# A change to a kernel

A Trainium2 kernel in Tile for eight cores. Each change is traced through the code before it is run; then its result is given, and at the end why.

## The inputs

From the reference program:

~~~python
D_MODEL = 1024
BATCH = 1
SEQ = 512
DEPTH = 2
N_MIXERS = 2
N_NSA_LAYERS = (DEPTH + N_MIXERS - 1) // N_MIXERS
N_DIFF_LAYERS = DEPTH // N_MIXERS
REL_BUCKETS = 32
REL_MAX_DIST = 128
N_BIAS_MAPS = 16
NSA_HEADS = 16
NSA_GROUPS = 4
NSA_HPG = NSA_HEADS // NSA_GROUPS
NSA_HEAD_DIM = D_MODEL // NSA_HEADS
NSA_WIDTH = NSA_HEADS * NSA_HEAD_DIM
NSA_KV = NSA_GROUPS * NSA_HEAD_DIM
CMP_BLOCK = 32
CMP_STRIDE = 16
CMP_HIDDEN = 2 * NSA_HEAD_DIM
SEL_BLOCK = 64
SEL_TOPK = 8
WINDOW = 512
NSA_QBLOCK = 64
NSA_SPLIT_SIZES = [NSA_WIDTH] + [NSA_KV] * 6 + [3 * NSA_HEADS, NSA_WIDTH]
NSA_IN = sum(NSA_SPLIT_SIZES)
DIFF_HEADS = 8
DIFF_HALF = D_MODEL // (2 * DIFF_HEADS)
DIFF_VDIM = 2 * DIFF_HALF
DIFF_WIDTH = DIFF_HEADS * DIFF_VDIM
DIFF_IN = 4 * DIFF_WIDTH
DIFF_QBLOCK = 128
NEG = -1e30
BIG = 1e9
EPS = 1e-6
kernel_name = "hybrid_nsa_diffattn_sandwich"
_drawn_inputs = setup_float32
def setup_float32(seed: int = 0) -> dict:
    key = jax.random.key(0)
    ks = jax.random.split(key, 20)
    nrm = jax.random.normal
    f32 = jnp.float32
    A, Bn = N_NSA_LAYERS, N_DIFF_LAYERS
    ld = CMP_BLOCK * NSA_HEAD_DIM
    return {
        "x": nrm(ks[0], (BATCH, SEQ, D_MODEL), f32),
        "rel_bias_table": 0.3 * nrm(ks[1], (REL_BUCKETS, N_BIAS_MAPS), f32),
        "norm_pre": 1.0 + 0.05 * nrm(ks[2], (DEPTH, D_MODEL), f32),
        "norm_post": 1.0 + 0.05 * nrm(ks[3], (DEPTH, D_MODEL), f32),
        "nsa_w_in": nrm(ks[4], (A, D_MODEL, NSA_IN), f32) * D_MODEL ** -0.5,
        "nsa_cmp_pe_k": 0.5 * nrm(ks[5], (A, CMP_BLOCK, NSA_HEAD_DIM), f32),
        "nsa_cmp_w1_k": nrm(ks[6], (A, ld, CMP_HIDDEN), f32) * ld ** -0.5,
        "nsa_cmp_w2_k": nrm(ks[7], (A, CMP_HIDDEN, NSA_HEAD_DIM), f32) * CMP_HIDDEN ** -0.5,
        "nsa_cmp_pe_v": 0.5 * nrm(ks[8], (A, CMP_BLOCK, NSA_HEAD_DIM), f32),
        "nsa_cmp_w1_v": nrm(ks[9], (A, ld, CMP_HIDDEN), f32) * ld ** -0.5,
        "nsa_cmp_w2_v": nrm(ks[10], (A, CMP_HIDDEN, NSA_HEAD_DIM), f32) * CMP_HIDDEN ** -0.5,
        "nsa_w_out": nrm(ks[11], (A, NSA_WIDTH, D_MODEL), f32) * NSA_WIDTH ** -0.5,
        "diff_w_in": nrm(ks[12], (Bn, D_MODEL, DIFF_IN), f32) * D_MODEL ** -0.5,
        "diff_lambda_q1": 0.1 * nrm(ks[13], (Bn, DIFF_HALF), f32),
        "diff_lambda_k1": 0.1 * nrm(ks[14], (Bn, DIFF_HALF), f32),
        "diff_lambda_q2": 0.1 * nrm(ks[15], (Bn, DIFF_HALF), f32),
        "diff_lambda_k2": 0.1 * nrm(ks[16], (Bn, DIFF_HALF), f32),
        "diff_subln": 1.0 + 0.05 * nrm(ks[17], (Bn, DIFF_WIDTH), f32),
        "diff_w_out": nrm(ks[18], (Bn, DIFF_WIDTH, D_MODEL), f32) * DIFF_WIDTH ** -0.5,
    }
def setup_float32(seed=0):
    import zlib
    import numpy as np
    out = dict(_drawn_inputs(seed))
    spreads = {}
    factors = {'diff_lambda_k1': 2.86, 'diff_lambda_k2': 3.076}
    for name, (base, spread) in spreads.items():
        noise = np.random.default_rng([zlib.crc32(name.encode()), seed]).standard_normal(out[name].shape)
        drawn = base * np.exp(spread * noise) if base else spread * noise
        out[name] = __import__('jax').numpy.asarray(drawn.astype(out[name].dtype))
    for name, factor in factors.items():
        out[name] = (out[name] * factor).astype(out[name].dtype)
    return out
def setup_inputs():
    return {k: jnp.asarray(v).astype(jnp.bfloat16) for k, v in setup_float32(0).items()}
~~~

## The kernel

This version passes the check below.

~~~python
import math
import numpy as np
import ml_dtypes
from concourse import mybir
import concourse.bass as bass
BF = mybir.dt.bfloat16
F32 = mybir.dt.float32
AF = mybir.ActivationFunctionType
OP = mybir.AluOpType
AX = mybir.AxisListType
RG = [list(range(8))]
MESH = ("core_a", "core_b", "hbm")
EPS = 1e-6
NEG = -1e30
LAMBDA_INIT = 0.8 - 0.6 * math.exp(-0.3)
NJ = 1040
J0 = 32
WX = 872
XNEAR = 225
def input_shard_spec():
    return {"rel_bias_table": (None, MESH)}
def _rel_bucket(n):
    n = np.maximum(n, 0)
    nf = np.maximum(n, 1).astype(np.float32)
    large = 16 + (np.log(nf / np.float32(16)) / np.float32(math.log(8.0)) * np.float32(16)).astype(np.int32)
    return np.where(n < 16, n, np.minimum(large, 31))
def _consts():
    dist = 512 - np.arange(NJ)
    onehot = np.zeros((33, NJ), np.float32)
    for j, d in enumerate(dist):
        onehot[32 if d < 0 else int(_rel_bucket(np.array(d))), j] = 1.0
    rev = np.zeros((128, 2, 128), np.float32)
    for p in range(128):
        for hh in range(2):
            rev[p, hh, 127 - (hh * 64 + p % 64)] = 1.0
    ident = np.eye(128, dtype=np.float32)
    m = np.arange(128)
    quad = (m[:, None] % 32 == m[None, :] % 32).astype(np.float32)
    blk = np.zeros((128, 4), np.float32)
    for p in range(128):
        if p % 32 != 31:
            blk[p, p // 32] = 1.0
    anyc = np.ones((128, 1), np.float32)
    anyc[:31, 0] = 0.0
    onehot[31, :] -= 1.0
    f = np.concatenate([quad, blk, anyc], axis=1)
    b = np.concatenate([rev.reshape(128, 256), ident], axis=1).astype(ml_dtypes.bfloat16)
    return onehot.astype(ml_dtypes.bfloat16), b, f
def kernel(tc, ins, outs):
    nc = tc.nc
    V, A, G, PE = nc.vector, nc.scalar, nc.gpsimd, nc.tensor
    onehot_np, cb_np, cf_np = _consts()
    onehot_d = nc.inline_tensor(onehot_np, name="c_onehot")
    cb_d = nc.inline_tensor(cb_np, name="c_bf")
    cf_d = nc.inline_tensor(cf_np, name="c_f32")
    rv_d = nc.dram_tensor("rv_scratch", [2, NJ], BF)
    x = ins["x"][0]
    w_in = ins["nsa_w_in"][0].rearrange("(k p) c -> p k c", p=128)
    dw_in = ins["diff_w_in"][0].rearrange("(k p) c -> p k c", p=128)
    with tc.sbuf_pool(name="sb", bufs=1) as sb, \
         tc.psum_pool(name="p_s", bufs=4) as p_s, \
         tc.psum_pool(name="p_m", bufs=2) as p_m, \
         tc.psum_pool(name="p_o", bufs=2) as p_o, \
         tc.manual_schedule(engines={mybir.EngineType.PE}):
        def T(shape, dt, name):
            return sb.tile(shape, dt, name=name)
        def MM(shape, name, dt=F32):
            return p_m.tile(shape, dt, name=name, tag="mm")
        def SS(shape, name, dt=F32):
            return p_s.tile(shape, dt, name=name, tag="ss")
        def OO(shape, name):
            return p_o.tile(shape, F32, name=name, tag="oo")
        warm = T([128, 512], BF, "warm")
        V.memset(warm[:], 0.0)
        ones = T([128, 128], BF, "ones")
        V.memset(ones[:], 1.0)
        mhalf = T([128, 4], F32, "mhalf")
        V.memset(mhalf[:], -0.5)
        tab = T([33, 2], BF, "tab")
        V.memset(tab[32:33, :], NEG)
        Vn = T([128, 4, 128], BF, "Vn")
        V2 = T([128, 4, 128], BF, "V2")
        hs = T([128, 2, 32], F32, "hs")
        V.memset(hs[:], 0.0)
        Pc = T([128, 2, 4, 32], BF, "Pc")
        V.memset(Pc[:], 0.0)
        gp8 = T([8, 128], BF, "gp8")
        oneh = T([33, NJ], BF, "oneh")
        cb = T([128, 384], BF, "cb")
        cf = T([128, 133], F32, "cf")
        xn = T([128, 4, 1024], BF, "xn")
        W1 = T([128, 8, 646], BF, "W1")
        A.dma_start(out=tab[0:32, :], in_=ins["rel_bias_table"][:, :])
        A.dma_start(out=oneh[:], in_=onehot_d[:, :])
        A.dma_start(out=gp8[:], in_=ins["norm_pre"][0].rearrange("(k p) -> k p", p=128))
        nc.sync.dma_start(out=cb[:], in_=cb_d[:, :])
        for t in range(4):
            nc.sync.dma_start(out=xn[:, t, :], in_=x[128 * t:128 * t + 128, :])
        pid = nc.partition_id()
        grp = pid // 2
        w_kv = w_in[:, :, 1024:2560].rearrange("p k (s c) -> p k s c", s=6)
        def load_kv(dst, first, step):
            for i in range(2):
                nc.sync.dma_start(out=W1[:, :, dst + 64 * i:dst + 64 * i + 64], in_=w_kv[:, :, first + i * step, bass.ds(grp * 64, 64)])
        nc.sync.dma_start(out=W1[:, :, 0:128], in_=w_in[:, :, bass.ds(pid * 128, 128)])
        load_kv(256, 2, 2)
        load_kv(384, 3, 2)
        nc.sync.dma_start(out=W1[:, :, 512:640], in_=w_in[:, :, bass.ds(pid * 128 + 2608, 128)])
        nc.sync.dma_start(out=W1[:, :, 640:646], in_=w_in[:, :, bass.ds(pid * 6 + 2560, 6)])
        load_kv(128, 0, 1)
        rev = cb[:, 0:256].rearrange("p (a b) -> p a b", a=2)
        ident = cb[:, 256:384]
        quad = cf[:, 0:128]
        blk = cf[:, 128:132]
        anyc = cf[:, 132:133]
        def heat(n, tile, width):
            for _ in range(n):
                PE.matmul(tile[:, 0:width], lhsT=warm[:, 0:128], rhs=warm[:, 0:width], start=True, stop=True, skip_group_check=True)
        pb = [MM([128, 512], "pb0"), MM([128, 512], "pb1"), OO([128, 512], "pb2")]
        heat(4, pb[0], 512)
        rv = T([2, NJ], BF, "rv")
        WT = T([128, 2, WX], BF, "WT")
        for i, (a, b) in enumerate(((0, 512), (512, 1024), (1024, NJ))):
            PE.matmul(pb[i][0:2, 0:b - a], lhsT=tab[:, :], rhs=oneh[:, a:b], start=True, stop=True, skip_group_check=True)
            if i == 1:
                A.activation(rv[:, a:b], pb[i][0:2, 0:b - a], AF.Copy)
            else:
                V.tensor_copy(rv[:, a:b], pb[i][0:2, 0:b - a])
        G.dma_start(out=rv_d[:, :], in_=rv[:])
        def rsqrt_mean(src, width, name, n=1):
            v = T([128, n], F32, name + "_v")
            r = T([128, n], F32, name + "_r")
            V.tensor_scalar(v[:], src, 1.0 / width, EPS, op0=OP.mult, op1=OP.add)
            G.tensor_tensor(r[:], v[:], mhalf[:, 0:n], op=OP.pow)
            return r
        pgp = p_o.tile([128, 8], BF, name="pgp", tag="oo")
        PE.transpose(pgp[:], gp8[:], ident[0:8, 0:8])
        gpf = T([128, 8], F32, "gpf")
        V.tensor_copy(gpf[:], pgp[:])
        xg = T([128, 8, 512], BF, "xg")
        xj = T([128, 1024], BF, "xj")
        sx = T([128, 4], F32, "sx")
        rn = T([128, 4], F32, "rn")
        rh = T([128, 4], F32, "rh")
        rq = T([128, 4], F32, "rq")
        rhi = T([128, 4], BF, "rhi")
        rlo = T([128, 4], F32, "rlo")
        dg = T([128, 2, 4, 128], BF, "dg")
        for v in range(2):
            tx = [SS([128, 4, 256], "tx", BF) for i in range(2)]
            for tt in range(2):
                t = 2 * v + tt
                A.activation(xj[:], xn[:, t, :], AF.Square, accum_out=sx[:, t:t + 1])
                for k in range(8):
                    PE.transpose(tx[k // 4][:, k % 4, 128 * tt:128 * tt + 128], xn[:, t, 128 * k:128 * k + 128], ident)
            c = slice(2 * v, 2 * v + 2)
            r_ = rsqrt_mean(sx[:, c], 1024, "rn%d" % v, 2)
            for k in range(8):
                if v == 1 and k in (2, 5, 7):
                    A.activation(xg[:, k, 256 * v:256 * v + 256], tx[k // 4][:, k % 4, :], AF.Copy, scale=gpf[:, k:k + 1])
                else:
                    V.tensor_scalar(xg[:, k, 256 * v:256 * v + 256], tx[k // 4][:, k % 4, :], gpf[:, k:k + 1], None, op0=OP.mult)
            if v == 0:
                for h in range(2):
                    base = rv_d[h:h + 1, J0:J0 + 1]
                    src = bass.AP(tensor=base.tensor, offset=base.offset, ap=[[1, 64], [64, 2], [1, WX]])
                    G.dma_start(out=WT[64 * h:64 * h + 64, :, :], in_=src)
            V.tensor_copy(rhi[:, c], r_[:])
            V.tensor_tensor(rlo[:, c], r_[:], rhi[:, c], op=OP.subtract)
            for t in range(2 * v, 2 * v + 2):
                V.tensor_scalar(dg[:, 0, t, :], ident, r_[:, t - 2 * v:t - 2 * v + 1], None, op0=OP.mult)
                A.activation(dg[:, 1, t, :], ident, AF.Copy, scale=rlo[:, t:t + 1])
            G.tensor_copy(rn[:, c], r_[:])
            G.tensor_scalar(rh[:, c], r_[:], 0.5, None, op0=OP.mult)
            G.tensor_scalar(rq[:, c], r_[:], 0.25, None, op0=OP.mult)
        C1 = T([128, 32, 128], BF, "C1")
        G.tensor_copy(C1[:, 0, 0:1], rn[:, 3:4])
        for i, s in enumerate("kv"):
            nc.sync.dma_start(out=C1[64 * i:64 * i + 64, :, :],
                              in_=ins["nsa_cmp_w1_" + s][0].rearrange("(j d) h -> d j h", d=64))
        nc.sync.dma_start(out=cf[:], in_=cf_d[:, :])
        pe = T([32, 128], BF, "pe")
        W2k = T([128, 2, 64], BF, "W2k")
        W2v = T([128, 64], BF, "W2v")
        for i, s in enumerate("kv"):
            nc.sync.dma_start(out=pe[:, 64 * i:64 * i + 64], in_=ins["nsa_cmp_pe_" + s][0])
        for i in range(2):
            nc.sync.dma_start(out=W2k[:, i, :], in_=ins["nsa_cmp_w2_k"][0])
        nc.sync.dma_start(out=W2v[:], in_=ins["nsa_cmp_w2_v"][0])
        WO = T([128, 8, 1024], BF, "WO")
        wo_r = ins["nsa_w_out"][0].rearrange("(k p) c -> p k c", p=128)
        for i in range(4):
            nc.sync.dma_start(out=WO[:, 2 * i:2 * i + 2, :], in_=wo_r[:, 2 * i:2 * i + 2, :])
        xres = T([128, 2, 256], BF, "xres")
        gpost = T([128, 2, 256], BF, "gpost")
        gpre2 = T([128, 256], BF, "gpre2")
        for q in range(4):
            sl = slice(32 * q, 32 * q + 32)
            cs = slice(256 * q, 256 * q + 256)
            nc.sync.dma_start(out=xres[sl, :, :], in_=x.rearrange("(v t) c -> t v c", v=2)[bass.ds(pid * 32, 32), :, cs])
            nc.sync.dma_start(out=gpost[sl, :, :], in_=ins["norm_post"][:, cs].unsqueeze(0).to_broadcast([32, 2, 256]))
            nc.sync.dma_start(out=gpre2[sl, :], in_=ins["norm_pre"][1, cs].unsqueeze(0).to_broadcast([32, 256]))
        D1 = T([128, 8, 4, 128], BF, "D1")
        def load_d1(i):
            nc.sync.dma_start(out=D1[:, :, i, :], in_=dw_in[:, :, bass.ds(pid * 128 + 1024 * i, 128)])
        load_d1(0)
        load_d1(1)
        lamv = T([128, 4, 64], BF, "lamv")
        for i, n in enumerate(("q1", "k1", "q2", "k2")):
            nc.sync.dma_start(out=lamv[:, i, :], in_=ins["diff_lambda_" + n][0:1, :].to_broadcast([128, 64]))
        sub = T([128, 128], BF, "sub")
        nc.sync.dma_start(out=sub[:], in_=ins["diff_subln"][0:1, bass.ds(pid * 128, 128)].to_broadcast([128, 128]))
        WO2 = T([128, 8, 1024], BF, "WO2")
        wo2_r = ins["diff_w_out"][0].rearrange("(k p) c -> p k c", p=128)
        qT = T([128, 512], BF, "qT")
        KA = T([128, 512], BF, "KA")
        KB = T([128, 512], BF, "KB")
        kvc = T([128, 544], BF, "kvc")
        rb = T([128, 512], F32, "rb")
        def proj1(p_, c0, v):
            for k in range(8):
                PE.matmul(p_[:, 256 * v:256 * v + 256], lhsT=W1[:, k, c0:c0 + 128], rhs=xg[:, k, 256 * v:256 * v + 256],
                          start=(k == 0), stop=(k == 7), skip_group_check=True)
        pq_ = MM([128, 512], "pq")
        heat(2, pq_, 512)
        proj1(pq_, 0, 0)
        proj1(pq_, 0, 1)
        pk_ = MM([128, 512], "pk")
        proj1(pk_, 256, 0)
        prb = OO([128, 512], "prb")
        for v in range(2):
            c = slice(256 * v, 256 * v + 256)
            for i in range(2):
                PE.matmul(prb[:, c], lhsT=ones[:], rhs=dg[:, i, 2 * v:2 * v + 2].rearrange("p a b -> p (a b)"),
                          start=(i == 0), stop=(i == 1), skip_group_check=True)
            A.activation(rb[:, c], prb[:, c], AF.Copy)
        proj1(pk_, 256, 1)
        V.scalar_tensor_tensor(qT[:], pq_[:], 0.125, rb[:], op0=OP.mult, op1=OP.mult)
        V.tensor_tensor(KA[:], pk_[:], rb[:], op=OP.mult)
        V.tensor_copy(KB[0:64, :], KA[64:128, :])
        A.activation(KB[64:128, :], KA[0:64, :], AF.Copy)
        pkv_ = MM([128, 512], "pkv")
        heat(4, pkv_, 512)
        class Att:
            def __init__(self, q, kk, t, name):
                self.t, self.name = t, name
                n = 128 * (t + 1)
                S = [SS([128, 512], "S") for h in range(2)]
                for h in range(2):
                    PE.matmul(S[h][:, 0:n], lhsT=q[64 * h:64 * h + 64, 128 * t:128 * t + 128],
                              rhs=kk[h][64 * h:64 * h + 64, 0:n], start=True, stop=False)
                a = max(0, n - 256)
                x0 = XNEAR + (128 if t == 0 else 0)
                for hh in range(2):
                    for h in range(2):
                        PE.matmul(S[h][:, a:n], lhsT=rev[64 * h:64 * h + 64, hh, :],
                                  rhs=WT[64 * h:64 * h + 64, hh, x0:x0 + n - a], start=False, stop=(hh == 1))
                self.P = T([128, 2, n], BF, "P" + name)
                self.l = T([128, 2], F32, "l" + name)
                for h in range(2):
                    nm = T([128, 1], F32, "nm%s%d" % (name, h))
                    V.tensor_reduce(nm[:], S[h][:, 0:n], axis=AX.X, op=OP.max, negate=True)
                    A.activation(self.P[:, h, :], S[h][:, 0:n], AF.Exp, bias=nm[:, 0:1], accum_out=self.l[:, h:h + 1])
            def transpose(self, num):
                t, name = self.t, self.name
                co = T([128, 2], F32, "co" + name)
                V.reciprocal(co[:], self.l[:])
                V.tensor_tensor(co[:], co[:], num, op=OP.mult)
                m = 2 * (t + 1)
                tp = MM([128, m, 128], "tp", BF)
                self.PT = T([128, m, 128], BF, "PT" + name)
                for h in range(2):
                    V.tensor_scalar(self.P[:, h, :], self.P[:, h, :], co[:, h:h + 1], None, op0=OP.mult)
                    for i in range(t + 1):
                        PE.transpose(tp[:, h * (t + 1) + i, :], self.P[:, h, 128 * i:128 * i + 128], ident)
                if t < 2:
                    A.activation(self.PT[:], tp[:], AF.Copy)
                else:
                    V.tensor_copy(self.PT[:, 0:t + 1, :], tp[:, 0:t + 1, :])
                    A.activation(self.PT[:, t + 1:m, :], tp[:, t + 1:m, :], AF.Copy)
            def values(self, out, vt):
                t = self.t
                for h in range(2):
                    for kt in range(t + 1):
                        PE.matmul(out(h), lhsT=self.PT[:, h * (t + 1) + kt, :], rhs=vt(kt), start=False, stop=False, skip_group_check=True)
        def open_o(name):
            O = OO([128, 2, 128], name)
            PE.matmul(O[:].rearrange("p a b -> p (a b)"), lhsT=warm[:, 0:128], rhs=warm[:, 0:256], start=True, stop=False, skip_group_check=True)
            return O
        kks = {1: (KA, KB), 2: (KB, KA)}
        att = {}
        O1 = {}
        def S1(b, t):
            att[b, t] = Att(qT, kks[b], t, "a%d%d" % (b, t))
        tz = T([128, 4, 134], F32, "tz")
        zs = T([128, 4, 128], F32, "zs")
        gr = T([128, 4, 6], F32, "gr")
        def natural1(t):
            p_ = MM([128, 262], "pnat")
            for k in range(8):
                PE.matmul(p_[:], lhsT=xg[:, k, 128 * t:128 * t + 128], rhs=W1[:, k, 384:646], start=(k == 0), stop=(k == 7))
            A.activation(tz[:, t, :], p_[:, 128:262], AF.Tanh, scale=rh[:, t:t + 1])
            A.activation(Vn[:, t, :], p_[:, 0:128], AF.Copy, scale=rn[:, t:t + 1])
            V.scalar_tensor_tensor(zs[:, t, :], tz[:, t, 0:128], 1.0, p_[:, 128:256], op0=OP.add, op1=OP.mult)
            G.tensor_scalar(gr[:, t, :], tz[:, t, 128:134], 1.0, rq[:, t:t + 1], op0=OP.add, op1=OP.mult)
        def tp1(b, t):
            att[b, t].transpose(gr[:, t, b:b + 4:3])
        def pv1(b, t):
            if t // 2 not in O1:
                O1[t // 2] = open_o("O1")
            att[b, t].values(lambda h: O1[t // 2][:, t % 2, 64 * h:64 * h + 64], lambda kt: Vn[:, kt, 64 * (b - 1):64 * b])
        he = T([128, 2, 32], F32, "he")
        hb = T([128, 2, 32], BF, "hb")
        kcT = T([128, 32], BF, "kcT")
        hv4 = T([128, 4, 32], BF, "hv4")
        V4 = T([128, 4, 64], BF, "V4")
        cm = T([128, 2, 4], F32, "cm")
        cl = T([128, 2, 4], F32, "cl")
        cs_ = T([128, 2, 4, 31], F32, "cs_")
        PcT = T([128, 2, 128], BF, "PcT")
        ph = {}
        def kvc_half(v):
            proj1(pkv_, 128, v)
            if v == 1:
                V.tensor_tensor(kvc[:, 0:512], pkv_[:], rb[:], op=OP.mult)
        def compress_pe():
            ppe = MM([128, 32], "ppe", BF)
            PE.transpose(ppe[:, :], pe[:, :], ident[0:32, 0:32])
            V.tensor_copy(kvc[:, 512:544], ppe[:, :])
        def compress_a(j0, j1):
            if j0 == 0:
                ph[0] = [SS([128, 33], "ph") for i in range(2)]
            for j in range(j0, j1):
                for i in range(2):
                    PE.matmul(ph[0][i][:], lhsT=C1[64 * i:64 * i + 64, j, :],
                              rhs=kvc[64 * i:64 * i + 64, j:j + 513:16], start=(j == 0), stop=(j == 31))
            if j1 == 32:
                for i in range(2):
                    V.tensor_copy(hpe[:, i, :], ph[0][i][:, 32:33])
                    V.tensor_scalar(hs[:, i, 0:31], ph[0][i][:, 0:31], hpe[:, i, :], None, op0=OP.add)
                A.activation(he[:], hs[:], AF.Tanh, scale=0.5)
                V.scalar_tensor_tensor(hb[:], he[:], 1.0, hs[:], op0=OP.add, op1=OP.mult)
        hpe = T([128, 2, 1], F32, "hpe")
        def compress_b():
            pkc = MM([128, 96], "pkc")
            PE.matmul(pkc[:, 0:32], lhsT=W2k[:].rearrange("p a b -> p (a b)"), rhs=hb[:, 0, :], start=True, stop=True, skip_group_check=True)
            V.tensor_scalar(kcT[:], pkc[:, 0:32], 0.5, None, op0=OP.mult)
            V.tensor_scalar(hv4[:], hb[:, 1:2, :].to_broadcast([128, 4, 32]), 0.5, None, op0=OP.mult)
            PE.matmul(pkc[:, 32:96], lhsT=hv4[:].rearrange("p a b -> p (a b)"), rhs=W2v[:], start=True, stop=True, skip_group_check=True)
            V.tensor_tensor(V4[:], pkc[:, 32:96].unsqueeze(1).to_broadcast([128, 4, 64]),
                            blk.unsqueeze(2).to_broadcast([128, 4, 64]), op=OP.mult)
        def compress_c():
            Sc = [SS([128, 4, 32], "Sc") for h in range(2)]
            for t in range(4):
                for h in range(2):
                    PE.matmul(Sc[h][:, t, 0:31], lhsT=qT[64 * h:64 * h + 64, 128 * t:128 * t + 128],
                              rhs=kcT[64 * h:64 * h + 64, 0:31], start=True, stop=False, skip_group_check=True)
                for hh in range(2):
                    xc = 384 - 128 * t
                    for h in range(2):
                        PE.matmul(Sc[h][:, t, 0:31], lhsT=rev[64 * h:64 * h + 64, hh, :],
                                  rhs=WT[64 * h:64 * h + 64, hh, xc:xc + 481:16],
                                  start=False, stop=(hh == 1), skip_group_check=True)
            for h in range(2):
                V.tensor_reduce(cm[:, h, :], Sc[h][:, :, 0:31], axis=AX.X, op=OP.max)
                V.tensor_tensor(cs_[:, h], Sc[h][:, :, 0:31], cm[:, h, :].unsqueeze(2).to_broadcast([128, 4, 31]), op=OP.subtract)
            A.activation(cs_[:], cs_[:], AF.Exp)
            V.tensor_reduce(cl[:], cs_[:], axis=AX.X, op=OP.add)
            V.reciprocal(cl[:], cl[:])
            V.tensor_tensor(cl[:], cl[:], gr[:].rearrange("p t (h b) -> p h t b", h=2)[:, :, :, 0], op=OP.mult)
            V.tensor_scalar(cl[:, :, 0], cl[:, :, 0], anyc, None, op0=OP.mult)
            V.tensor_tensor(Pc[:, :, :, 0:31], cs_[:], cl[:].unsqueeze(3).to_broadcast([128, 2, 4, 31]), op=OP.mult)
        def compress_d():
            ptc = MM([128, 2, 128], "ptc", BF)
            for h in range(2):
                PE.transpose(ptc[:, h, :], Pc[:, h].rearrange("p a b -> p (a b)"), ident)
            V.tensor_copy(PcT[:], ptc[:])
        og = T([128, 4, 128], BF, "og")
        def pvc(t):
            O = O1[t // 2]
            for h in range(2):
                PE.matmul(O[:, t % 2, 64 * h:64 * h + 64], lhsT=PcT[:, h, :], rhs=V4[:, t, :], start=False, stop=True, skip_group_check=True)
            V.tensor_tensor(og[:, t, :], O[:, t % 2, :], zs[:, t, :], op=OP.mult)
        def send_heads(src, hv, name):
            pt = MM([128, 2, 128], name + "_pt", BF)
            for i in range(2):
                PE.transpose(pt[:, i, :], src[:, 2 * hv + i, :], ident)
            oT = T([128, 8, 32], BF, name + "_oT")
            V.tensor_copy(oT[:].rearrange("p s f -> p (s f)"), pt[:].rearrange("p a b -> p (a b)"))
            oA = T([128, 8, 32], BF, name + "_oA")
            with tc.collective(replica_groups=RG, shared_outs=[oA[:]], sems=1, stream=name) as cc:
                (recv,) = cc.sems
                inc = cc.remote_dma_broadcast_einops(oA[:], oT[:], remote_sem=recv, rearrange="R p S f -> S p R f")
                cc.wait_inc(recv, inc, acquire=[oA[:]])
            return oA
        def allgather(dst, src, pat, name):
            with tc.collective(replica_groups=RG, shared_outs=[dst[:]], sems=1, stream=name) as cc:
                (recv,) = cc.sems
                inc = cc.remote_dma_broadcast_einops(dst[:], src[:], remote_sem=recv, repeat=pat)
                cc.wait_inc(recv, inc, acquire=[dst[:]])
        class Out:
            def __init__(self, oA, wo, layer, name):
                self.oA, self.wo, self.layer, self.name = oA, wo, layer, name
                self.y = MM([128, 256], name + "_y")
            def mm(self, r0, r1):
                for r in range(r0, r1):
                    for q in range(4):
                        PE.matmul(self.y[32 * q:32 * q + 32, :], lhsT=self.oA[:, r, :], rhs=self.wo[:, r, 256 * q:256 * q + 256],
                                  start=(r == 0), stop=(r == 7), skip_group_check=True, tile_position=(0, 32 * q))
            def squares(self):
                name = self.name
                junk = T([128, 256], BF, name + "_junk")
                self.ss = T([128, 1], F32, name + "_ss")
                A.activation(junk[:], self.y[:], AF.Square, accum_out=self.ss[:])
                self.gy = T([128, 256], F32, name + "_gy")
                V.tensor_tensor(self.gy[:], self.y[:], gpost[:, self.layer, :], op=OP.mult)
            def rstd(self):
                pr = MM([128, 1], self.name + "_p")
                PE.matmul(pr[:], lhsT=quad, rhs=self.ss[:], start=True, stop=True)
                self.r = rsqrt_mean(pr[:], 1024, self.name + "_n")
            def add(self, resid, odt):
                res = T([128, 256], odt, self.name + "_res")
                V.scalar_tensor_tensor(res[:], self.gy[:], self.r[:, 0:1], resid, op0=OP.mult, op1=OP.add)
                return res
        x1 = {}
        U = {}
        u2 = {}
        s3 = {}
        def xsq(hv):
            s3[hv] = T([128, 3], F32, "s3%d" % hv)
            jx = T([128, 256], BF, "jx%d" % hv)
            A.activation(jx[:], xres[:, hv, :], AF.Square, accum_out=s3[hv][:, 2:3])
        def cross(hv, o):
            jx = T([128, 256], BF, "jy%d" % hv)
            A.activation(jx[:], o.gy[:], AF.Square, accum_out=s3[hv][:, 0:1])
            jz = T([128, 256], F32, "jz%d" % hv)
            V.tensor_tensor_reduce(out=jz[:], in0=o.gy[:], in1=xres[:, hv, :], scale=2.0, scalar=0.0, op0=OP.mult, op1=OP.add, accum_out=s3[hv][:, 1:2])
        def second_norm(hv, o):
            name = "n2%d" % hv
            p3 = MM([128, 3], name + "_p")
            PE.matmul(p3[:], lhsT=quad, rhs=s3[hv][:], start=True, stop=True)
            p3s = T([128, 3], F32, name + "_s")
            V.tensor_copy(p3s[:], p3[:])
            w = T([128, 1], F32, name + "_w")
            r = o.r[:, 0:1]
            V.scalar_tensor_tensor(w[:], p3s[:, 0:1], r, p3s[:, 1:2], op0=OP.mult, op1=OP.add)
            V.scalar_tensor_tensor(w[:], w[:], r, p3s[:, 2:3], op0=OP.mult, op1=OP.add)
            r2 = rsqrt_mean(w[:], 1024, name)
            x1[hv] = o.add(xres[:, hv, :], F32)
            u2[hv] = T([128, 2, 128], BF, "u2%d" % hv)
            V.scalar_tensor_tensor(u2[hv][:].rearrange("p a b -> p (a b)"), x1[hv][:], r2[:, 0:1], gpre2[:], op0=OP.mult, op1=OP.mult)
        def send_u(hv):
            pt = MM([128, 2, 128], "pu2", BF)
            for j in range(2):
                PE.transpose(pt[:, j, :], u2[hv][:, j, :], ident)
            u2T = T([128, 8, 32], BF, "u2T%d" % hv)
            V.tensor_copy(u2T[:].rearrange("p (q j) t -> p j q t", q=4), pt[:].rearrange("p j (q t) -> p j q t", q=4))
            U[hv] = T([128, 8, 8, 32], BF, "U%d" % hv)
            allgather(U[hv], u2T, "R p k f -> S p k R f", "ag%d" % hv)
        q2 = T([128, 512], BF, "q2")
        k2 = T([128, 512], BF, "k2")
        tz2 = T([128, 4, 128], F32, "tz2")
        z2 = T([128, 4, 128], F32, "z2")
        subh = T([128, 128], F32, "subh")
        def proj2(hv, i):
            u, dst = U[hv], (q2, k2)[i]
            p_ = MM([128, 256], "pproj2")
            for k in range(8):
                PE.matmul(p_[:], lhsT=D1[:, k, i, :], rhs=u[:, k, :, :].rearrange("p a b -> p (a b)"), start=(k == 0), stop=(k == 7))
            A.activation(dst[:, 256 * hv:256 * hv + 256], p_[:], AF.Copy, scale=0.125 if i == 0 else 1.0)
        def natural2(t):
            u, tt = U[t // 2], t % 2
            p_ = MM([128, 256], "pnat2")
            for k in range(8):
                PE.matmul(p_[:], lhsT=u[:, k, 4 * tt:4 * tt + 4, :].rearrange("p a b -> p (a b)"), rhs=D1[:, k, 2:4, :], start=(k == 0), stop=(k == 7))
            A.activation(tz2[:, t, :], p_[:, 128:256], AF.Tanh, scale=0.5)
            V.tensor_copy(V2[:, t, :], p_[:, 0:128])
            V.scalar_tensor_tensor(z2[:, t, :], tz2[:, t, :], 1.0, p_[:, 128:256], op0=OP.add, op1=OP.mult)
            G.tensor_tensor(z2[:, t, :], z2[:, t, :], subh[:], op=OP.mult)
        lp = T([128, 2, 64], F32, "lp")
        le = T([128, 2], F32, "le")
        mapw = T([128, 2], F32, "mapw")
        def lam():
            G.tensor_scalar(subh[:], sub[:], 0.5 * (1.0 - LAMBDA_INIT), None, op0=OP.mult)
            for i in range(2):
                G.tensor_tensor(lp[:, i, :], lamv[:, 2 * i, :], lamv[:, 2 * i + 1, :], op=OP.mult)
            V.tensor_reduce(le[:], lp[:], axis=AX.X, op=OP.add)
            A.activation(le[:], le[:], AF.Exp)
            G.memset(mapw[:, 0:1], 1.0)
            V.tensor_tensor(mapw[:, 1:2], le[:, 1:2], le[:, 0:1], op=OP.subtract)
            V.tensor_scalar(mapw[:, 1:2], mapw[:, 1:2], -LAMBDA_INIT, None, op0=OP.add)
        od = T([128, 4, 128], BF, "od")
        O2 = {}
        def S2(t):
            att[3, t] = Att(q2, (k2, k2), t, "d%d" % t)
        def tp2(t):
            att[3, t].transpose(mapw[:])
        def pv2(t):
            if t // 2 not in O2:
                O2[t // 2] = open_o("O2")
            o = O2[t // 2][:, t % 2, :]
            att[3, t].values(lambda m: o, lambda kt: V2[:, kt, :])
            jd = T([128, 128], BF, "jd%d" % t)
            sd = T([128, 1], F32, "sd%d" % t)
            A.activation(jd[:], o, AF.Square, accum_out=sd[:])
            rd = rsqrt_mean(sd[:], 128, "rd%d" % t)
            V.scalar_tensor_tensor(od[:, t, :], o, rd[:, 0:1], z2[:, t, :], op0=OP.mult, op1=OP.mult)
        ov = outs[0][0].rearrange("(v r t) c -> v t r c", v=2, t=32)
        def finish(hv, o):
            fin = o.add(x1[hv][:], BF)
            FA = T([128, 8, 256], BF, "FA%d" % hv)
            allgather(FA, fin, "R p f -> S p R f", "fin%d" % hv)
            for q in range(4):
                eng = nc.scalar if hv == 1 and q % 2 else nc.sync
                eng.dma_start(out=ov[hv][:, :, 256 * q:256 * q + 256], in_=FA[32 * q:32 * q + 32, :, :])
        S1(1, 0)
        S1(2, 0)
        natural1(0)
        S1(1, 1)
        natural1(1)
        tp1(1, 0)
        tp1(2, 0)
        S1(2, 1)
        kvc_half(0)
        pv1(1, 0)
        pv1(2, 0)
        S1(1, 2)
        kvc_half(1)
        tp1(1, 1)
        tp1(2, 1)
        natural1(2)
        pv1(1, 1)
        pv1(2, 1)
        compress_pe()
        S1(2, 2)
        compress_a(0, 16)
        tp1(1, 2)
        compress_a(16, 32)
        S1(1, 3)
        natural1(3)
        compress_b()
        tp1(2, 2)
        compress_c()
        pv1(1, 2)
        S1(2, 3)
        pv1(2, 2)
        compress_d()
        tp1(1, 3)
        pvc(0)
        pvc(1)
        pvc(2)
        pv1(1, 3)
        oA0 = send_heads(og, 0, "a0")
        tp1(2, 3)
        xsq(0)
        xsq(1)
        lam()
        pv1(2, 3)
        pvc(3)
        oA1 = send_heads(og, 1, "a1")
        V.tensor_copy(D1[:, :, 2:4, 0:1].rearrange("p k i c -> p k (i c)"), oA1[:, :, 0:2])
        load_d1(2)
        load_d1(3)
        y0 = Out(oA0, WO, 0, "o10")
        y0.mm(0, 8)
        y0.squares()
        y1 = Out(oA1, WO, 0, "o11")
        y1.mm(0, 4)
        y0.rstd()
        cross(0, y0)
        y1.mm(4, 8)
        second_norm(0, y0)
        y1.squares()
        y1.rstd()
        cross(1, y1)
        second_norm(1, y1)
        send_u(0)
        send_u(1)
        V.tensor_copy(WO2[:, :, 0:1], U[1][:, 0, :, 0:1])
        for i in range(4):
            nc.sync.dma_start(out=WO2[:, 2 * i:2 * i + 2, :], in_=wo2_r[:, 2 * i:2 * i + 2, :])
        proj2(0, 1)
        proj2(0, 0)
        S2(0)
        natural2(0)
        S2(1)
        proj2(1, 1)
        proj2(1, 0)
        tp2(0)
        S2(2)
        natural2(1)
        pv2(0)
        S2(3)
        tp2(1)
        natural2(2)
        pv2(1)
        natural2(3)
        tp2(2)
        oB0 = send_heads(od, 0, "b0")
        pv2(2)
        tp2(3)
        pv2(3)
        w0 = Out(oB0, WO2, 1, "o20")
        w0.mm(0, 4)
        oB1 = send_heads(od, 1, "b1")
        w0.mm(4, 8)
        w0.squares()
        w0.rstd()
        finish(0, w0)
        w1 = Out(oB1, WO2, 1, "o21")
        w1.mm(0, 8)
        w1.squares()
        w1.rstd()
        finish(1, w1)
~~~

## The check

Each version is built for the chip and then run in the instruction-level simulator with its race detector on. The run must end, and the outputs must be finite and agree with the reference within bounds. A version can fail by a data race, a semaphore race, a deadlock, NaN or inf, wrong values, a read of memory that it has not written, or a refusal by the build. The simulator fills memory that was never written with NaN and refuses most reads of bytes that still belong to an earlier tile. Tile gives a tile its slot at its first write; tiles of one tag take their slots in the order in which the code first writes them, while other ready work may be reordered; a deadlock over slots is found when the kernel is built. The race detector takes semaphore waits and drains, with what follows from them, as order. Queue order serves between TensorE's matmuls and transposes, except in the row-tile case below; on another engine it does not order a compute instruction's write after an earlier compute instruction's read, whatever the distance. It also counts as data races, when nothing orders them, two engines on one PSUM bank and 32-partition quadrant, reads included; two matmuls from different row tiles of one tiling mode into one bank and quadrant; and two Pool instructions in which different Q7 cores both read or both write the same 16 partitions, the cores being counted from each operand's start partition. A wait on an engine's compute instruction covers its earlier compute instructions. Most reads of SBUF or PSUM bytes last written under another tensor's name are refused, padding included.

## Change 1, to the kernel above

~~~diff
--- before.py
+++ after.py
@@ -103,36 +103,35 @@
             for i in range(2):
                 nc.sync.dma_start(out=W1[:, :, dst + 64 * i:dst + 64 * i + 64], in_=w_kv[:, :, first + i * step, bass.ds(grp * 64, 64)])
         nc.sync.dma_start(out=W1[:, :, 0:128], in_=w_in[:, :, bass.ds(pid * 128, 128)])
-        load_kv(256, 2, 2)
-        load_kv(384, 3, 2)
-        nc.sync.dma_start(out=W1[:, :, 512:640], in_=w_in[:, :, bass.ds(pid * 128 + 2608, 128)])
-        nc.sync.dma_start(out=W1[:, :, 640:646], in_=w_in[:, :, bass.ds(pid * 6 + 2560, 6)])
-        load_kv(128, 0, 1)
         rev = cb[:, 0:256].rearrange("p (a b) -> p a b", a=2)
         ident = cb[:, 256:384]
         quad = cf[:, 0:128]
         blk = cf[:, 128:132]
         anyc = cf[:, 132:133]
-        def heat(n, tile, width):
+        def heat(n, width=256, spare=OO):
+            d = spare([128, 512], "heat")
             for _ in range(n):
-                PE.matmul(tile[:, 0:width], lhsT=warm[:, 0:128], rhs=warm[:, 0:width], start=True, stop=True, skip_group_check=True)
-        pb = [MM([128, 512], "pb0"), MM([128, 512], "pb1"), OO([128, 512], "pb2")]
-        heat(4, pb[0], 512)
-        rv = T([2, NJ], BF, "rv")
-        WT = T([128, 2, WX], BF, "WT")
-        for i, (a, b) in enumerate(((0, 512), (512, 1024), (1024, NJ))):
-            PE.matmul(pb[i][0:2, 0:b - a], lhsT=tab[:, :], rhs=oneh[:, a:b], start=True, stop=True, skip_group_check=True)
-            if i == 1:
-                A.activation(rv[:, a:b], pb[i][0:2, 0:b - a], AF.Copy)
-            else:
-                V.tensor_copy(rv[:, a:b], pb[i][0:2, 0:b - a])
-        G.dma_start(out=rv_d[:, :], in_=rv[:])
+                PE.matmul(d[:, 0:width], lhsT=warm[:, 0:128], rhs=warm[:, 0:width], start=True, stop=True, skip_group_check=True)
         def rsqrt_mean(src, width, name, n=1):
             v = T([128, n], F32, name + "_v")
             r = T([128, n], F32, name + "_r")
             V.tensor_scalar(v[:], src, 1.0 / width, EPS, op0=OP.mult, op1=OP.add)
             G.tensor_tensor(r[:], v[:], mhalf[:, 0:n], op=OP.pow)
             return r
+        heat(8, 512)
+        rv = T([2, NJ], BF, "rv")
+        WT = T([128, 2, WX], BF, "WT")
+        def bias_row():
+            pb = [MM([128, 512], "pb0"), MM([128, 512], "pb1"), OO([128, 512], "pb2")]
+            for i, (a, b) in enumerate(((0, 512), (512, 1024), (1024, NJ))):
+                PE.matmul(pb[i][0:2, 0:b - a], lhsT=tab[:, :], rhs=oneh[:, a:b], start=True, stop=True, skip_group_check=True)
+                if i == 1:
+                    A.activation(rv[:, a:b], pb[i][0:2, 0:b - a], AF.Copy)
+                else:
+                    V.tensor_copy(rv[:, a:b], pb[i][0:2, 0:b - a])
+            nc.sync.dma_start(out=rv_d[:, :], in_=rv[:])
+            load_kv(256, 2, 2)
+            load_kv(384, 3, 2)
         pgp = p_o.tile([128, 8], BF, name="pgp", tag="oo")
         PE.transpose(pgp[:], gp8[:], ident[0:8, 0:8])
         gpf = T([128, 8], F32, "gpf")
@@ -151,12 +150,14 @@
             for tt in range(2):
                 t = 2 * v + tt
                 A.activation(xj[:], xn[:, t, :], AF.Square, accum_out=sx[:, t:t + 1])
+                if t == 1:
+                    bias_row()
                 for k in range(8):
                     PE.transpose(tx[k // 4][:, k % 4, 128 * tt:128 * tt + 128], xn[:, t, 128 * k:128 * k + 128], ident)
             c = slice(2 * v, 2 * v + 2)
             r_ = rsqrt_mean(sx[:, c], 1024, "rn%d" % v, 2)
             for k in range(8):
-                if v == 1 and k in (2, 5, 7):
+                if v == 1 and k in (5, 7):
                     A.activation(xg[:, k, 256 * v:256 * v + 256], tx[k // 4][:, k % 4, :], AF.Copy, scale=gpf[:, k:k + 1])
                 else:
                     V.tensor_scalar(xg[:, k, 256 * v:256 * v + 256], tx[k // 4][:, k % 4, :], gpf[:, k:k + 1], None, op0=OP.mult)
@@ -165,6 +166,10 @@
                     base = rv_d[h:h + 1, J0:J0 + 1]
                     src = bass.AP(tensor=base.tensor, offset=base.offset, ap=[[1, 64], [64, 2], [1, WX]])
                     G.dma_start(out=WT[64 * h:64 * h + 64, :, :], in_=src)
+                G.tensor_copy(W1[:, 0, 512:513], r_[:, 0:1])
+                nc.sync.dma_start(out=W1[:, :, 512:640], in_=w_in[:, :, bass.ds(pid * 128 + 2608, 128)])
+                nc.sync.dma_start(out=W1[:, :, 640:646], in_=w_in[:, :, bass.ds(pid * 6 + 2560, 6)])
+                load_kv(128, 0, 1)
             V.tensor_copy(rhi[:, c], r_[:])
             V.tensor_tensor(rlo[:, c], r_[:], rhi[:, c], op=OP.subtract)
             for t in range(2 * v, 2 * v + 2):
@@ -208,8 +213,8 @@
         lamv = T([128, 4, 64], BF, "lamv")
         for i, n in enumerate(("q1", "k1", "q2", "k2")):
             nc.sync.dma_start(out=lamv[:, i, :], in_=ins["diff_lambda_" + n][0:1, :].to_broadcast([128, 64]))
-        sub = T([128, 128], BF, "sub")
-        nc.sync.dma_start(out=sub[:], in_=ins["diff_subln"][0:1, bass.ds(pid * 128, 128)].to_broadcast([128, 128]))
+        sub = T([128, 1], BF, "sub")
+        nc.sync.dma_start(out=sub[:], in_=ins["diff_subln"][0:1, bass.ds(pid * 128, 128)].rearrange("o p -> p o"))
         WO2 = T([128, 8, 1024], BF, "WO2")
         wo2_r = ins["diff_w_out"][0].rearrange("(k p) c -> p k c", p=128)
         qT = T([128, 512], BF, "qT")
@@ -222,7 +227,6 @@
                 PE.matmul(p_[:, 256 * v:256 * v + 256], lhsT=W1[:, k, c0:c0 + 128], rhs=xg[:, k, 256 * v:256 * v + 256],
                           start=(k == 0), stop=(k == 7), skip_group_check=True)
         pq_ = MM([128, 512], "pq")
-        heat(2, pq_, 512)
         proj1(pq_, 0, 0)
         proj1(pq_, 0, 1)
         pk_ = MM([128, 512], "pk")
@@ -239,8 +243,6 @@
         V.tensor_tensor(KA[:], pk_[:], rb[:], op=OP.mult)
         V.tensor_copy(KB[0:64, :], KA[64:128, :])
         A.activation(KB[64:128, :], KA[0:64, :], AF.Copy)
-        pkv_ = MM([128, 512], "pkv")
-        heat(4, pkv_, 512)
         class Att:
             def __init__(self, q, kk, t, name):
                 self.t, self.name = t, name
@@ -320,9 +322,10 @@
         PcT = T([128, 2, 128], BF, "PcT")
         ph = {}
         def kvc_half(v):
-            proj1(pkv_, 128, v)
-            if v == 1:
-                V.tensor_tensor(kvc[:, 0:512], pkv_[:], rb[:], op=OP.mult)
+            p_ = MM([128, 512], "pkv")
+            proj1(p_, 128, v)
+            c = slice(256 * v, 256 * v + 256)
+            V.tensor_tensor(kvc[:, c], p_[:, c], rb[:, c], op=OP.mult)
         def compress_pe():
             ppe = MM([128, 32], "ppe", BF)
             PE.transpose(ppe[:, :], pe[:, :], ident[0:32, 0:32])
@@ -381,12 +384,16 @@
             for h in range(2):
                 PE.matmul(O[:, t % 2, 64 * h:64 * h + 64], lhsT=PcT[:, h, :], rhs=V4[:, t, :], start=False, stop=True, skip_group_check=True)
             V.tensor_tensor(og[:, t, :], O[:, t % 2, :], zs[:, t, :], op=OP.mult)
-        def send_heads(src, hv, name):
+        def send_heads(src, hv, name, gain=None):
             pt = MM([128, 2, 128], name + "_pt", BF)
             for i in range(2):
                 PE.transpose(pt[:, i, :], src[:, 2 * hv + i, :], ident)
             oT = T([128, 8, 32], BF, name + "_oT")
-            V.tensor_copy(oT[:].rearrange("p s f -> p (s f)"), pt[:].rearrange("p a b -> p (a b)"))
+            src_ = pt[:].rearrange("p a b -> p (a b)")
+            if gain is None:
+                V.tensor_copy(oT[:].rearrange("p s f -> p (s f)"), src_)
+            else:
+                V.tensor_scalar(oT[:].rearrange("p s f -> p (s f)"), src_, gain, None, op0=OP.mult)
             oA = T([128, 8, 32], BF, name + "_oA")
             with tc.collective(replica_groups=RG, shared_outs=[oA[:]], sems=1, stream=name) as cc:
                 (recv,) = cc.sems
@@ -461,7 +468,7 @@
         k2 = T([128, 512], BF, "k2")
         tz2 = T([128, 4, 128], F32, "tz2")
         z2 = T([128, 4, 128], F32, "z2")
-        subh = T([128, 128], F32, "subh")
+        subh = T([128, 1], F32, "subh")
         def proj2(hv, i):
             u, dst = U[hv], (q2, k2)[i]
             p_ = MM([128, 256], "pproj2")
@@ -474,9 +481,8 @@
             for k in range(8):
                 PE.matmul(p_[:], lhsT=u[:, k, 4 * tt:4 * tt + 4, :].rearrange("p a b -> p (a b)"), rhs=D1[:, k, 2:4, :], start=(k == 0), stop=(k == 7))
             A.activation(tz2[:, t, :], p_[:, 128:256], AF.Tanh, scale=0.5)
-            V.tensor_copy(V2[:, t, :], p_[:, 0:128])
+            A.activation(V2[:, t, :], p_[:, 0:128], AF.Copy)
             V.scalar_tensor_tensor(z2[:, t, :], tz2[:, t, :], 1.0, p_[:, 128:256], op0=OP.add, op1=OP.mult)
-            G.tensor_tensor(z2[:, t, :], z2[:, t, :], subh[:], op=OP.mult)
         lp = T([128, 2, 64], F32, "lp")
         le = T([128, 2], F32, "le")
         mapw = T([128, 2], F32, "mapw")
@@ -518,44 +524,44 @@
         natural1(0)
         S1(1, 1)
         natural1(1)
+        S1(2, 1)
         tp1(1, 0)
         tp1(2, 0)
-        S1(2, 1)
         kvc_half(0)
+        S1(1, 2)
         pv1(1, 0)
         pv1(2, 0)
-        S1(1, 2)
+        tp1(1, 1)
         kvc_half(1)
-        tp1(1, 1)
         tp1(2, 1)
+        S1(2, 2)
         natural1(2)
         pv1(1, 1)
         pv1(2, 1)
         compress_pe()
-        S1(2, 2)
-        compress_a(0, 16)
+        natural1(3)
+        S1(1, 3)
         tp1(1, 2)
-        compress_a(16, 32)
-        S1(1, 3)
-        natural1(3)
+        compress_a(0, 32)
+        tp1(2, 2)
+        S1(2, 3)
+        pv1(1, 2)
         compress_b()
-        tp1(2, 2)
+        pv1(2, 2)
         compress_c()
-        pv1(1, 2)
-        S1(2, 3)
-        pv1(2, 2)
+        tp1(1, 3)
+        heat(3, spare=SS)
         compress_d()
-        tp1(1, 3)
+        pv1(1, 3)
         pvc(0)
         pvc(1)
+        tp1(2, 3)
+        oA0 = send_heads(og, 0, "a0")
         pvc(2)
-        pv1(1, 3)
-        oA0 = send_heads(og, 0, "a0")
-        tp1(2, 3)
+        pv1(2, 3)
         xsq(0)
         xsq(1)
         lam()
-        pv1(2, 3)
         pvc(3)
         oA1 = send_heads(og, 1, "a1")
         V.tensor_copy(D1[:, :, 2:4, 0:1].rearrange("p k i c -> p k (i c)"), oA1[:, :, 0:2])
@@ -571,42 +577,48 @@
         y1.mm(4, 8)
         second_norm(0, y0)
         y1.squares()
+        heat(3)
         y1.rstd()
         cross(1, y1)
+        heat(3)
         second_norm(1, y1)
+        heat(3)
         send_u(0)
+        heat(6)
         send_u(1)
         V.tensor_copy(WO2[:, :, 0:1], U[1][:, 0, :, 0:1])
         for i in range(4):
             nc.sync.dma_start(out=WO2[:, 2 * i:2 * i + 2, :], in_=wo2_r[:, 2 * i:2 * i + 2, :])
         proj2(0, 1)
         proj2(0, 0)
+        natural2(0)
         S2(0)
-        natural2(0)
         S2(1)
+        natural2(1)
         proj2(1, 1)
+        tp2(0)
         proj2(1, 0)
-        tp2(0)
+        tp2(1)
         S2(2)
-        natural2(1)
         pv2(0)
+        natural2(2)
         S2(3)
-        tp2(1)
-        natural2(2)
         pv2(1)
         natural2(3)
         tp2(2)
-        oB0 = send_heads(od, 0, "b0")
+        oB0 = send_heads(od, 0, "b0", subh[:, 0:1])
         pv2(2)
         tp2(3)
+        heat(2, spare=SS)
         pv2(3)
         w0 = Out(oB0, WO2, 1, "o20")
-        w0.mm(0, 4)
-        oB1 = send_heads(od, 1, "b1")
-        w0.mm(4, 8)
+        w0.mm(0, 6)
+        oB1 = send_heads(od, 1, "b1", subh[:, 0:1])
+        w0.mm(6, 8)
         w0.squares()
         w0.rstd()
         finish(0, w0)
+        heat(4)
         w1 = Out(oB1, WO2, 1, "o21")
         w1.mm(0, 8)
         w1.squares()
~~~

### Trace

1. The hunks in order.
 - Prologue: six W1 loads leave the early sync queue. `heat(n, width=256, spare=OO)` now takes its own PSUM tile (tag oo or ss). The bias row becomes `bias_row()`, and its rv_d store moves from the Pool queue to sync, followed by the `load_kv(256…)` and `load_kv(384…)` loads.
 - Norm loop: `bias_row()` runs at t == 1. ScalarE takes k in (5, 7). `G.tensor_copy(W1[:, 0, 512:513], r_[:, 0:1])` precedes the remaining W1 loads.
 - `sub` and `subh` become [128, 1].
 - The two heats and the shared `pkv_` go; `kvc_half` takes its own MM tile per half.
 - `send_heads` gains `gain`; `natural2` loses its subh product, and V2 is written by ScalarE.
 - The two call lists are reordered and heats are added.

2. Are all W1 columns still written before use? 0:128 is loaded early. `load_kv(256, 2, 2)` gives 256:384 and `load_kv(384, 3, 2)` gives 384:512, both at t = 1. At v = 0, after the rsqrt, come 512:640, 640:646 and `load_kv(128, 0, 1)` for 128:256. The readers are proj1 at 0, 256 and 128, and natural1 at 384:646; all are traced after the norm loop. The six ranges cover 0:646.

3. Could the sync queue block on itself? Its written order is cb, xn, W1 0:128, rv_d store, two load_kv, then the 512:640 load. The rv_d store waits for rv, which needs tab and oneh (ScalarE queue) and pb from PE. PE needs warm, then gp8 and cb for pgp, then xn tile 0 for the t = 0 transposes; all of those loads stand ahead on the queues. The 512:640 load waits for the Pool copy of r_, which needs sx 0:2 from xn tiles 0 and 1, also ahead. No edge points to a later sync entry.

4. The Pool copy writes column 512 of row k = 0 and the DMA then writes over it. That is a write after a write on one tracked tile, so Tile puts a semaphore between them. r_ is written and read by Pool on 128 partitions with the same start, so each core reads its own 16. The fp32 to bf16 cast is an ordinary copy, and the DMA replaces the value.

5. rv_d: the store is on sync, the WT read on Pool through a hand-built AP with `tensor=base.tensor`. Is the read ordered after it? The Trainium skill says two DMAs are not ordered even on one queue and that the completion semaphore is what orders them. Store and read name the same DRAM tensor, in trace order t = 1, then v = 0's tail, so Tile's access history gives read after write. The largest offset is 32 + 63 + 64 + 871 = 1030, below NJ = 1040, so the read stays in its row.

6. Slots of tag oo, in write order: heat(8), pgp, pb2, prb, O1[0], O1[1], then the layer 1 tail heats, O2[0], O2[1], heat(4). pb2 needs only the heat tile to be over, and PE itself ends it. prb waits for gpf's read of pgp. O1[0] waits for the copy of pb2 into rv. The first tail heat stands after `pvc(3)` has been issued, so both O1 tiles have all their accessors behind them. O2[0] and O2[1] follow released heats. heat(4) stands after pv2(3), and O2[0]'s last readers come from pv2(1). No wait points forward in PE order.

7. The heats with `spare=SS`. Tag ss before the first: S1(1,3) two, ph two, S1(2,3) two, Sc two, heat one. With four slots, heat needs S1(2,3)'s first tile: its reduce and exp need only S and nm, no later PE work. Sc needs ph's slots, freed by the V reads that end compress_a. The second, before pv2(3), follows S2(2) and S2(3) and needs one S2(2) tile, already read for tp2(2). A heat tile has no reader; its release hangs on its matmuls alone. 512 fp32 columns fill exactly one bank.

8. MM has two slots. pb0 and pb1 drain into rv; pq and pk follow. pnat, tp, pkv, ppe, pkc and ptc each have readers that need no later PE entry: pkc's second matmul needs hv4, from hb of compress_a, which is complete. In the tail, y0 and y1 are as before, and pr comes after y0.squares. w0 holds one slot from mm(0, 6) while b1's pt takes the other; w0.mm(6, 8) then needs no new slot. Nothing closes into a cycle.

9. kvc_half: each trip writes columns 256v:256v+256 of its own tile with `start=(k == 0)` and reads only `p_[:, c]`. v = 0 fills kvc 0:256, v = 1 fills 256:512, and compress_pe fills 512:544 before compress_a(0, 32). For j = 31 the slice ends at column 543. With j0 = 0 and j1 = 32 both inner branches run.

10. Layer 1 order. tp1(b, t) needs gr[:, t]: natural1(0), (1), (2) and (3) precede tp1(·,0), (·,1), (·,2) and (·,3). Each pv1(b, t) follows its tp1. compress_c needs gr for all four t, and natural1(3) stands well before. pvc(0) and pvc(1) come after compress_d and precede `send_heads(og, 0, "a0")`, which transposes og 0 and 1 only. pvc(2) has pv1(1,2) and pv1(2,2) behind it. pvc(3) follows pv1(1,3) and pv1(2,3).

11. Can V's read of O1[1] in pvc(2) collide with pv1(2,3) in that same bank? Both belong to one tile, and Tile's bank tracker serialises two engines there. The accumulation is kept too: no start=True is issued into O1[1] after open_o, so the `has_written` bits of slice 1 stay set, and `stop` has no effect on them, as the Trainium skill's PSUM page says.

12. Layer 2. S2(0) and S2(1) read q2 and k2 up to 256, given by proj2(0,·). S2(2) follows both proj2(1,·). pv2(t) needs tp2(t), V2 up to t and z2[t]: natural2(0) and (1) stand before pv2(0), (2) before pv2(1), (3) before pv2(2). b0 comes after pv2(1), b1 after pv2(3). The p_ bank in natural2 is read by ScalarE twice and V once, serialised as one tile.

13. Does the gain land on the right axis? Before, subh varied over the free axis of z2, the channels, on every token. After the PE transpose, pt has channels on partitions, so `subh[:, 0:1]` multiplies channel p by subln[pid·128 + p]. rd is taken from o before the gain in both versions. The factor 0.5·(1 − LAMBDA_INIT) stays in lam(). Only a bf16 rounding moves.

14. Operands: fp32 [128, 1] scalar in SBUF, bf16 PSUM input, bf16 SBUF output, legal on VectorE. The sub load is 128 one-element rows, from a source of step 1 after `rearrange("o p -> p o")`; one 2-byte descriptor each, slow but far below 65,535. Both buffers shrink, so space does not grow.

15. Nothing found stays open. The riskiest access is the WT read of rv_d across two queues, closed by the shared tensor name in `bass.AP(tensor=base.tensor…)`, which Tile's dependency record orders after `nc.sync.dma_start(out=rv_d…)`. A smaller doubt is the builder's view of the one-element-row load of sub. The forecast is a pass.

Verdict before the run: it passes the check (chance of passing: 86 in 100).

### Result

The version passed the check.

## Why change 1 passed

A near version deadlocked:

~~~text
concourse.bass_interp.DeadlockException: Deadlock detected!
Tile heat_824 (needed by I-825, InstMatmult from kernel.py::114) is waiting for a slot of tag 'oo' of pool 'p_o' (bufs=2); all of that tag's slots are held by O1_524, O1_751.
If the tiles on a line above must be live at the same time, raise bufs= for their tag or give some of them another tag.
Core 0, ins I-826, InstMatmult from kernel.py::114 deadlocked waiting for instruction I-825, InstMatmult from kernel.py::114 to start in instruction I-826
Core 0, ins I-827, InstMatmult from kernel.py::114 deadlocked waiting for instruction I-826, InstMatmult from kernel.py::114 to start in instruction I-827
[cut]
~~~

From that version to this one:

~~~diff
--- before.py
+++ after.py
@@ -109,6 +109,6 @@
         blk = cf[:, 128:132]
         anyc = cf[:, 132:133]
-        def heat(n, width=256):
-            d = OO([128, 512], "heat")
+        def heat(n, width=256, spare=OO):
+            d = spare([128, 512], "heat")
             for _ in range(n):
                 PE.matmul(d[:, 0:width], lhsT=warm[:, 0:128], rhs=warm[:, 0:width], start=True, stop=True, skip_group_check=True)
@@ -551,5 +551,5 @@
         compress_c()
         tp1(1, 3)
-        heat(3)
+        heat(3, spare=SS)
         compress_d()
         pv1(1, 3)
@@ -610,5 +610,5 @@
         pv2(2)
         tp2(3)
-        heat(2)
+        heat(2, spare=SS)
         pv2(3)
         w0 = Out(oB0, WO2, 1, "o20")
~~~

The place where it could most easily have broken is `heat(3, spare=SS)` between `tp1(1, 3)` and `compress_d()`. Tag 'oo' has two slots. There `pv1(1, 0)` and `pv1(1, 2)` have already opened both `O1` tiles. The first is finished only by `pvc(1)` and VectorE's read into `og`, the second by `pvc(3)`; both stand later in the code, and TensorE is under `tc.manual_schedule`, so its instructions keep the written order.

In the near version `heat` always took `d = OO([128, 512], "heat")`. The message says `heat_824` waits for a slot of 'oo' while `O1_524` and `O1_751` hold all of them: the heat waits for a release that its own TensorE successors must bring about. The message gives no call, but this is the one heat whose place fits two live `O1` tiles.

With `spare=SS` that tile draws on the four slots of 'ss'. The four tiles before it are two of `S1(2, 3)` and two `Sc`; the heat takes the slot of an `S1(2, 3)` tile, freed by a `V.tensor_reduce` and an `Exp` that need no later matmul.

The deciding rule, that a tile waits at its first write until a slot of its tag is released, comes from the message and the check's text.

On a chip. No chip run of this version is shown, and a pass in the simulator leaves that open.

The trace in hindsight. Step 7 decided it: it counts the 'ss' tiles and finds the slot that the heat takes freed by work already issued. Step 6 complements it, placing every heat that still uses 'oo' where no two `O1` tiles are live. Neither step says that 'oo' would deadlock at that call.

Step 1, "six W1 loads leave the early sync queue", is false: the five removed lines issue eight DMAs, since each of the three `load_kv` calls issues two.

Step 13, "Only a bf16 rounding moves", is inexact. `od` is still rounded to bf16 before the transpose, and the gain's product is rounded to bf16 again in `oT`, where the old copy was exact, so one rounding is added.

Step 15 ranked the `rv_d` read as the riskiest access; the near run points to the heat's slot instead. The pass settles, for the simulator, step 15's doubt about the load of `sub` and step 5's ordering of the `rv_d` store before the `WT` reads.

To carry over. When filler matmuls get a tile of their own under a fixed TensorE order, list the tiles of that tag still live at each call and check that one is released without any later TensorE instruction.
